# A change to a kernel

A Trainium2 kernel in Tile. Each change is traced through the code before it is run; then its result is given, and at the end why.

## The inputs

From the reference program:

~~~python
D_MODEL = 1024
BATCH = 1
SEQ = 1024
DEPTH = 2
N_A_LAYERS = DEPTH // 2
N_B_LAYERS = DEPTH - N_A_LAYERS
MLSTM_HEADS = 8
MLSTM_QK_DIM = D_MODEL // 2 // MLSTM_HEADS
MLSTM_V_DIM = D_MODEL // MLSTM_HEADS
MLSTM_CHUNK = 64
MLSTM_SPLITS = [MLSTM_HEADS * MLSTM_QK_DIM, MLSTM_HEADS * MLSTM_QK_DIM, MLSTM_HEADS * MLSTM_V_DIM,
                MLSTM_HEADS * MLSTM_V_DIM, MLSTM_HEADS, MLSTM_HEADS]
MLSTM_IN = sum(MLSTM_SPLITS)
FOX_HEADS = 16
FOX_HEAD_DIM = D_MODEL // FOX_HEADS
FOX_BLOCK = 128
D_FF = 2816
CONV_WIDTH = 3
EPS = 1e-6
kernel_name = 'hybrid_mlstm_fox_yoco_trunk'
_drawn_inputs = setup_inputs
def setup_inputs(seed: int = 0) -> dict:
    key = jax.random.key(seed)
    ks = jax.random.split(key, 24)
    D, H = D_MODEL, MLSTM_HEADS
    f32 = jnp.float32
    def nrm(k, shape, scale):
        return jax.random.normal(k, shape, f32) * scale
    def gain(k, shape):
        return 1.0 + 0.05 * jax.random.normal(k, shape, f32)
    x = jax.random.normal(ks[0], (BATCH, SEQ, D), f32)
    norm_mix_pre = gain(ks[1], (DEPTH, D))
    norm_mix_post = gain(ks[2], (DEPTH, D))
    norm_ffn_pre = gain(ks[3], (DEPTH, D))
    norm_ffn_post = gain(ks[4], (DEPTH, D))
    mlstm_w_in = nrm(ks[5], (N_A_LAYERS, D, MLSTM_IN), D ** -0.5)
    mlstm_b_gate = jnp.concatenate([
        nrm(ks[6], (N_A_LAYERS, H), 0.1),
        jax.random.uniform(ks[7], (N_A_LAYERS, H), f32, minval=3.0, maxval=6.0)], axis=-1)
    mlstm_norm = gain(ks[8], (N_A_LAYERS, H * MLSTM_V_DIM))
    mlstm_w_out = nrm(ks[9], (N_A_LAYERS, H * MLSTM_V_DIM, D), (H * MLSTM_V_DIM) ** -0.5)
    kv_norm = gain(ks[10], (D,))
    kv_w = nrm(ks[11], (D, 2 * D + FOX_HEADS), D ** -0.5)
    kv_b_f = jax.random.uniform(ks[12], (FOX_HEADS,), f32, minval=1.0, maxval=6.0)
    fox_w_qg = nrm(ks[13], (N_B_LAYERS, D, 2 * D), D ** -0.5)
    fox_w_out = nrm(ks[14], (N_B_LAYERS, D, D), D ** -0.5)
    ffn_w_up = nrm(ks[15], (DEPTH, D, 2 * D_FF), D ** -0.5)
    ffn_conv_w = nrm(ks[16], (DEPTH, CONV_WIDTH, 2 * D_FF), CONV_WIDTH ** -0.5)
    ffn_conv_b = nrm(ks[17], (DEPTH, 2 * D_FF), 0.02)
    ffn_w_down = nrm(ks[18], (DEPTH, D_FF, D), D_FF ** -0.5)
    return {'x': x, 'norm_mix_pre': norm_mix_pre, 'norm_mix_post': norm_mix_post,
            'norm_ffn_pre': norm_ffn_pre, 'norm_ffn_post': norm_ffn_post,
            'mlstm_w_in': mlstm_w_in, 'mlstm_b_gate': mlstm_b_gate, 'mlstm_norm': mlstm_norm,
            'mlstm_w_out': mlstm_w_out, 'kv_norm': kv_norm, 'kv_w': kv_w, 'kv_b_f': kv_b_f,
            'fox_w_qg': fox_w_qg, 'fox_w_out': fox_w_out, 'ffn_w_up': ffn_w_up,
            'ffn_conv_w': ffn_conv_w, 'ffn_conv_b': ffn_conv_b, 'ffn_w_down': ffn_w_down}
def setup_inputs(seed=0):
    import zlib
    import numpy as np
    out = dict(_drawn_inputs(seed))
    spreads = {}
    factors = {}
    for name, (base, spread) in spreads.items():
        noise = np.random.default_rng([zlib.crc32(name.encode()), seed]).standard_normal(out[name].shape)
        drawn = base * np.exp(spread * noise) if base else spread * noise
        out[name] = __import__('jax').numpy.asarray(drawn.astype(out[name].dtype))
    for name, factor in factors.items():
        out[name] = (out[name] * factor).astype(out[name].dtype)
    return out
~~~

## The kernel

This version passes the check below. Parts that the changes do not touch are left out, as marked.

~~~python
from contextlib import ExitStack
from functools import partial
import concourse.bass as bass
import concourse.tile as tile
from concourse import mybir
from concourse.masks import make_identity
from concourse._compat import with_exitstack
F32 = mybir.dt.float32
F32R = mybir.dt.float32r
BF16 = mybir.dt.bfloat16
I32 = mybir.dt.int32
AF = mybir.ActivationFunctionType
ALU = mybir.AluOpType
AX = mybir.AxisListType
PSUM = bass.MemoryType.PSUM
DRAM = bass.MemoryType.DRAM
P = 128
S = 1024
D = 1024
NT = S // P
ND = D // P
EPS = 1e-6
SEPS = 1e-3
NEG = -1e30
GUESS = float(0x5f3759df - (1 << 31))
NSLOT = 33
HOP = 120.0
PIECES = (8, 20, 26, 32, 38)
QUOTA = [(48, 56, 20, 20)] + [(33, 37, 33, 37)] * 6 + [(24, 24, 24, 24)]
WIDE = {14: 1032, 31: 1032, 0: 1088, 1: 1088, 2: 1088, 3: 1088, 15: 1088, 29: 1088}
class Core:
    def __init__(self, ctx, tc):
        self.tc = tc
        nc = self.nc = tc.nc
        self.arena = ctx.enter_context(tc.tile_pool(name="arena", bufs=1))
        c = self.const = ctx.enter_context(tc.tile_pool(name="const", bufs=1))
        self.dram = ctx.enter_context(tc.tile_pool(name="dram", bufs=1, space=DRAM))
        pp = ctx.enter_context(tc.tile_pool(name="psum", bufs=1, space=PSUM))
        self.ident = c.tile([P, P], F32, name="ident")
        make_identity(nc, self.ident)
        self.identb = c.tile([P, P], BF16, name="identb")
        nc.vector.tensor_copy(self.identb, self.ident)
        self.maskb = c.tile([P, P], BF16, name="maskb")
        nc.gpsimd.memset(self.maskb, 0.0)
        nc.gpsimd.affine_select(out=self.maskb, in_=self.maskb, pattern=[[-1, P]],
                                compare_op=ALU.is_ge, fill=NEG, base=0, channel_multiplier=1)
        self.xh = c.tile([P, ND, S], F32R, name="xh")
        self.xl = c.tile([P, ND, S], F32R, name="xl")
        self.eps = c.tile([P, 1], F32, name="eps")
        nc.gpsimd.memset(self.eps, EPS)
        self.junk = c.tile([P, 512], F32, name="junk")
        self.ring = c.tile([P, 64, 8], F32, name="ring")
        self.nring = 0
        self.slots = {}
        self.two = pp.tile([P, 1024], F32, name="two")
        self.b = [pp.tile([P, 512], F32, name=f"b{i}") for i in range(6)]
        self.count = {}
    def slot(self, i, dt):
        if self.slots.get(i, (None, None))[1] != dt:
            self.slots[i] = self.arena.tile([P, WIDE.get(i, 1024)], dt, tag=f"s{i}", name=f"s{i}"), dt
        return self.slots[i][0]
    def f(self, i, n=1024):
        return self.slot(i, F32)[:, :n]
    def r(self, i, n=1024):
        return self.slot(i, F32R)[:, :n]
    def wide(self, *banks):
        if not banks:
            return [(self.two, 0, 1024)]
        return [(self.b[i], 512 * n, 512 * n + 512) for n, i in enumerate(banks)]
    @staticmethod
    def at(wide, c, n=512):
        for v, lo, hi in wide:
            if lo <= c < hi:
                return v[:, c - lo:c - lo + n]
    def in_order(self):
        return self.tc.manual_schedule(engines={mybir.EngineType.PE})
    def turn(self, key, items):
        n = self.count.get(key, 0)
        self.count[key] = n + 1
        return items[n % len(items)]
    def bank(self, key, banks):
        i = self.turn(key, banks)
        return self.two[:, :512] if i < 0 else self.b[i]
    def stile(self, n):
        self.nring += 1
        return self.ring[:, self.nring % 64, :n]
    def rsqrt(self, v, h, n):
# ... lines 88 to 91 left out
        for _ in range(3):
# ... lines 93 to 98 left out
        return y
    def rms_scale(self, src, root=True):
        nc = self.nc
        ss, h = self.stile(1), self.stile(1)
        if not isinstance(src, list):
            src = [(src, 0, D)]
        for n, (part, a, b) in enumerate(src):
            acc = ss if n == 0 else self.stile(1)
            nc.scalar.activation(self.junk.bitcast(BF16)[:, a:b], part, AF.Square, accum_out=acc)
# ... lines 108 to 121 left out
    def split(self, hi, lo, src):
        self.nc.scalar.copy(hi, src)
        self.nc.vector.tensor_tensor(lo, src, hi, ALU.subtract)
    def transpose_split(self, h, hi, lo, banks):
        for b in range(2):
            tp = self.b[banks[b]].rearrange("p (d t) -> p d t", d=4)
            for d in range(4):
                e = 4 * b + d
                self.nc.tensor.transpose(tp[:, d], h[:, e * P:(e + 1) * P], self.ident)
            self.split(hi[:, 4 * b:4 * b + 4], lo[:, 4 * b:4 * b + 4], tp)
    def tail_a(self, z, y, res, t, gpost, store, root=True):
        nc = self.nc
        rs = self.rms_scale(y, root)
        for part, a, b in y if isinstance(y, list) else [(y, 0, D)]:
            nc.vector.scalar_tensor_tensor(z[:, a:b], part, rs, gpost[:, a:b], ALU.mult, ALU.mult)
        c = 608
        nc.gpsimd.tensor_tensor(res[:, c:], res[:, c:], z[:, c:], ALU.add)
        nc.vector.tensor_tensor(res[:, :c], res[:, :c], z[:, :c], ALU.add)
        nc.sync.dma_start(store[t * P:(t + 1) * P, :], res)
    def tail_b(self, h, z, g, root=True):
        rs = self.rms_scale(z, root)
        if g is None:
            self.nc.scalar.activation(h, z, AF.Copy, scale=rs)
        else:
            self.nc.vector.scalar_tensor_tensor(h, z, rs, g, ALU.mult, ALU.mult)
    def tail_c(self, h, t, banks):
        cols = slice(t * P, (t + 1) * P)
        self.transpose_split(h, self.xh[:, :, cols], self.xl[:, :, cols], banks)
    def bcast_row(self, tile_, row):
        self.nc.sync.dma_start(tile_, row.partition_broadcast(P))
    def load_w(self, w, ranges, gain, his, los, raws, later=None):
        nc = self.nc
        n = sum(b - a for a, b in ranges)
        nd = ND // len(his)
        wh, wl = [], []
        for j, (sh, sl, sr) in enumerate(zip(his, los, raws)):
            raw = self.f(sr, nd * n).rearrange("p (d c) -> p d c", d=nd)
            hi = self.r(sh, nd * n).rearrange("p (d c) -> p d c", d=nd)
            lo = self.r(sl, nd * n).rearrange("p (d c) -> p d c", d=nd)
            o = 0
            for a, b in ranges:
                nc.sync.dma_start(raw[:, :, o:o + b - a],
                                  w[j * nd * P:(j + 1) * nd * P, a:b].rearrange("(d p) c -> p d c", p=P))
                o += b - a
            todo = []
            if gain is not None:
                todo.append(partial(nc.gpsimd.tensor_tensor, raw, raw,
                                    gain[:, j * nd:j * nd + nd].unsqueeze(2).broadcast_to([P, nd, n]), ALU.mult))
            e = nd if later is None else 2
            todo += [partial(self.split, hi[:, i:i + e], lo[:, i:i + e], raw[:, i:i + e]) for i in range(0, nd, e)]
            if later is None:
                for do in todo:
                    do()
            else:
                later += todo
            wh += [hi[:, d] for d in range(nd)]
            wl += [lo[:, d] for d in range(nd)]
        return wh, wl
    def load_rows(self, w, d, gain, sh, sl, sr):
        nc = self.nc
        hi, lo, raw = self.r(sh), self.r(sl), self.f(sr)
        nc.sync.dma_start(raw, w[d * P:(d + 1) * P, :])
        if gain is None:
            self.split(hi, lo, raw)
        else:
            g = gain[:, d:d + 1]
            nc.scalar.activation(hi, raw, AF.Copy, scale=g)
            nc.vector.scalar_tensor_tensor(lo, raw, g, hi, ALU.mult, ALU.subtract)
        return hi, lo
    def acc(self, out, terms):
        n = len(terms)
        for i, (st, mv) in enumerate(terms):
            self.nc.tensor.matmul(out, st, mv, start=i == 0, stop=i == n - 1)
    def proj_T(self, ps, w, c, n=512):
        wh, wl = w
        cs = slice(c, c + n)
        self.acc(ps, [(st[d], mv[:, d, cs]) for d in range(ND)
                      for st, mv in ((wh, self.xh), (wh, self.xl), (wl, self.xh))])
    def proj(self, ps, t, w):
        wh, wl = w
        cols = slice(t * P, (t + 1) * P)
        self.acc(ps, [(st[:, d, cols], mv[d]) for d in range(ND)
                      for st, mv in ((self.xh, wh), (self.xh, wl), (self.xl, wh))])
    def out_steps(self, ps, t, w, k0, k1):
        cols = slice(t * P, (t + 1) * P)
        for kk in range(k0, k1):
            wh, wl = w[kk]
            sh, sl = self.xh[:, kk, cols], self.xl[:, kk, cols]
            for st, mv in ((sh, wh), (sh, wl), (sl, wh)):
                for c in (0, 512):
                    self.nc.tensor.matmul(self.at(ps, c), st, mv[:, c:c + 512],
                                          start=kk == 0 and st is sh and mv is wh, stop=kk == 7 and st is sl)
                yield
    def out_proj(self, ps, t, w, k0=0, k1=8):
        for _ in self.out_steps(ps, t, w, k0, k1):
            pass
    def log_sigmoid(self, z, n, tmp):
# ... lines 219 to 229 left out
        nc.vector.scalar_tensor_tensor(q, q, 1.0, s, ALU.add, ALU.mult)
        nc.vector.tensor_scalar(z, z, 0.0, None, ALU.min)
        nc.vector.scalar_tensor_tensor(z, q, -2.0, z, ALU.mult, ALU.add)
def conv_params(k, conv_w, conv_b, name, slot, i):
    nc = k.nc
    n = conv_b.shape[0] // P
    cp = k.const.tile([P, 4, n], F32, name=name)
    cr = k.f(slot, 512).rearrange("p (j c) -> p j c", j=4)[:n]
    nc.sync.dma_start(cr[:, 0:3], conv_w.rearrange("j (f p) -> f j p", p=P))
    nc.sync.dma_start(cr[:, 3], conv_b.rearrange("(f p) -> f p", p=P))
    ps = k.b[i][:, :4 * n].rearrange("p (j n) -> p j n", j=4)
    for j in range(4):
        nc.tensor.transpose(ps[:, j], cr[:, j], k.ident[:n, :n])
    nc.vector.tensor_copy(cp, ps)
    return cp
def mlstm(k, x, gpre, w_in, b_gate, hnorm, w_out, gpost, gnext, scr, x1, params, follow):
    nc = k.nc
    H = 8
# ... lines 248 to 255 left out
    k.bcast_row(bgb, b_gate)
    def v_tile(gi, t, w, n=256):
        ps = k.bank(*nat)[:, :n]
        k.proj(ps, t, w)
        s, j = k.turn("ve", [(s, j) for j in range(3) for s in (6, 7)])
        ve = k.f(s)[:, j * 258:(j + 1) * 258].rearrange("p (h e) -> p h e", h=2)
        nc.gpsimd.memset(ve[:, :, 128:129], 1.0)
        nc.scalar.copy(ve[:, :, 0:128], ps[:, 0:256].rearrange("p (h e) -> p h e", h=2))
        nc.sync.dma_start(scr["v"][t * P:(t + 1) * P, 2 * gi:2 * gi + 2, :], ve)
        if gi == 0:
            nc.vector.tensor_tensor(Gi[:, t], ps[:, 256:264], bgb[:, 0:8], ALU.add)
            nc.vector.tensor_tensor(Gf[:, t], ps[:, 264:272], bgb[:, 8:16], ALU.add)
    def v_weights(gi, his, los, raws):
        r = [(1024 + gi * 256, 1280 + gi * 256)]
        if gi == 0:
            r.append((3072, 3088))
        return k.load_w(w_in, r, None, his, los, raws)
    def o_tile(gi, t, w, *ring):
        ps = k.bank(*ring)[:, :256]
        k.proj(ps, t, w)
        j = k.turn("so", range(4))
        so = k.f(24)[:, j * 256:(j + 1) * 256]
        nc.scalar.activation(so, ps, AF.Tanh, scale=0.5)
        nc.gpsimd.tensor_scalar(so, so, 0.5, 0.5, ALU.mult, ALU.add)
        nc.sync.dma_start(scr["so"][t * P:(t + 1) * P, gi * 256:(gi + 1) * 256], so)
    def o_weights(gi, his, los, raws):
        return k.load_w(w_in, [(2048 + gi * 256, 2304 + gi * 256)], None, his, los, raws)
    def rows_of(src, slot, *banks):
        ps = k.wide(*banks)
        for t in range(NT):
            nc.tensor.transpose(k.at(ps, t * P, P)[:H], src[:, t, :], k.ident)
        r = k.f(slot)[:H]
        for part, a, b in ps:
            nc.vector.tensor_copy(r[:, a:b], part[:H])
        return r
    def chunked(r):
        return r.rearrange("h (c t) -> h c t", t=P)
# ... lines 293 to 341 left out
    gcols = k.const.tile([P, 3, NT, H], F32, name="gcols")
    cols = k.b[0][:, :3 * NT * H].rearrange("p (j c h) -> p j c h", j=3, c=NT)
# ... lines 344 to 347 left out
    decb = k.const.tile([P, 4, NT], F32, name="decb")
# ... lines 349 to 351 left out
    hn = k.const.tile([P, ND], F32, name="hn")
    nc.sync.dma_start(hn, hnorm.rearrange("(d p) -> p d", p=P))
    for gi, his, los, raws in ((2, (12, 13), (17, 18), (14, 16)), (3, (0, 1), (2, 3), (15, 29))):
# ... lines 355 to 358 left out
        sh, sl, sr = ((8, 10, 4), (9, 11, 5), (12, 17, 14), (13, 18, 16))[p]
# ... lines 360 to 377 left out
        sh, sl, sr = ((0, 2, 15), (1, 3, 29), (8, 10, 4), (9, 11, 5))[p]
# ... lines 379 to 391 left out
    def four(a):
        return a.rearrange("p (r t) -> p r t", r=4)
# ... lines 394 to 398 left out
        qk, qn = k.f((19, 20)[e]), k.f((21, 22)[e])
# ... lines 400 to 418 left out
    def scores(c, o):
        for j in range(2):
            sp = four(k.b[j])
            rows = slice(j * 64, (j + 1) * 64)
            for p in range(4):
                nc.tensor.matmul(sp[:, p], o["kc"][rows, p], o["qc"][rows, p], start=True, stop=True)
            nc.vector.tensor_tensor(pm[:, j], sp, o["rb"][:, j], ALU.mult)
    def update(c, o, ps):
# ... lines 427 to 431 left out
        for p in ps:
            U = k.b[p % 2]
# ... lines 434 to 475 left out
    def gate(c):
        nc.sync.dma_start(so, scr["so"][c * P:(c + 1) * P])
    def heads(c, num, rs):
        for p in range(4):
            for j in range(2):
                hd = 2 * p + j
                nc.vector.scalar_tensor_tensor(hs[:, hd * P:(hd + 1) * P], num[p, j][:, 0:128],
                                               rs[:, hd:hd + 1], so[:, hd * P:(hd + 1) * P], ALU.mult, ALU.mult)
        if 0 < c < NT - 1:
            gate(c + 1)
    def turn_heads(c):
        k.tail_c(hs, c, (2, 3))
    def turn_next(c):
        k.tail_c(k.f(28), c, (0, 1))
    w = []
    def out_weights(*slots):
        for ss in slots:
            w.append(k.load_rows(w_out, len(w), hn, *ss))
    def res_of(c):
        return k.f((24, 27)[c % 2])
    def project(c, between, cut=7):
        y = k.wide() if c < NT - 1 else k.wide(4, 5)
        nc.sync.dma_start(res_of(c), x[c * P:(c + 1) * P, :])
        k.out_proj(y, c, w, 0, cut)
        between()
        k.out_proj(y, c, w, cut, 8)
        k.tail_a(k.f(28), y, res_of(c), c, k.f(32), x1, False)
        k.tail_b(k.f(28), res_of(c), k.f(30), False)
# ... lines 504 to 514 left out
    def o2(*ts):
        for t in ts:
            o_tile(2, t, ow[2], "nat2", (-1, 5))
    def o3(*ts):
        for t in ts:
            o_tile(3, t, ow[3], "nat3", (-1,))
# ... lines 521 to 527 left out
        nd = numerators(0, cur)
# ... lines 529 to 536 left out
        nd = numerators(1, nxt)
# ... lines 538 to 549 left out
            def between():
                turn_heads(i)
                turn_next(i - 2)
# ... lines 553 to 557 left out
        for _ in range(12):
            next(follow)
        project(NT - 1, lambda: turn_next(NT - 2), 8)
        for _ in range(84):
            next(follow)
        turn_next(NT - 1)
def ffn(k, m, w_up, cps, layer, w_down, gpost, src, dst, follow):
    nc = k.nc
    NF = 22
    G = 2
    LAST = 4
    cp = cps[layer]
    seen = [0] * NT
    def yacc(t):
        return k.f(m["Y"][t])
    def cv():
        return k.f(k.turn("cv", m["C"]))
    def weights(f, part):
        col = part * NF + f
        sh, sl = m["W"][(2 * f + part) % 3]
        return k.load_w(w_up, [(col * P, (col + 1) * P)], None, (sh,), (sl,), (k.turn("raw", m["R"]),))
    us = [k.wide(2, 3), k.wide(4, 5)]
    def up(part, w, c, n):
        wh, wl = w
        cs = slice(c, c + n)
        for d in range(ND):
            for i, (st, mv) in enumerate(((wh, k.xh), (wh, k.xl), (wl, k.xh))):
                nc.tensor.matmul(k.at(us[part], c, n), st[d], mv[:, d, cs], start=d == 0 and i == 0 and c % 512 == 0,
                                 stop=d == ND - 1 and i == 2 and c + n in (512, S))
                yield
    def conv(f, part):
        col = part * NF + f
        u = us[part]
        y = cv()
        for v, a, b in u:
            nc.scalar.activation(y[:, a:b], v, AF.Identity, bias=cp[:, 3, col:col + 1], scale=cp[:, 2, col:col + 1])
        for j in (1, 2):
            for v, a, b in u:
                e = min(b + j, S)
                nc.vector.scalar_tensor_tensor(y[:, a + j:e], v[:, :e - a - j], cp[:, 2 - j, col:col + 1], y[:, a + j:e],
                                               ALU.mult, ALU.add)
        return y
    def wdown(f):
        sh, sl = m["W"][(2 * NF - 3 + f - (NF - 2)) % 3] if f >= NF - 2 else k.turn("wd", (m["D"][0:2], m["D"][2:4]))
        return k.load_rows(w_down, f, None, sh, sl, k.turn("raw", m["R"]))
    def act(f):
        return m["W"][(2 * NF - 1) % 3] if f == NF - 1 else k.turn("at", (m["A"][0:2], m["A"][2:4], m["A"][4:6]))
    def down(items, t, part=None, ps=None):
        cs = slice(t * P, (t + 1) * P)
        ps = ps or k.wide(*k.turn("y", ((), (0, 1))))
        for n, (ah, al, wh, wl) in enumerate(items):
# ... lines 609 to 627 left out
    for f in range(NF):
# ... lines 629 to 638 left out
        nc.vector.tensor_tensor(y, g, y, ALU.mult)
        sh, sl = act(f)
        ah, al = k.r(sh), k.r(sl)
        k.split(ah, al, y)
        if prev is not None:
            for t in range(NT):
                down(prev, t)
            prev = None
        cur.append((ah, al, *wdown(f)))
        if len(cur) == G and f < NF - LAST:
            prev, cur = cur, []
    gpb = k.f(m["G"])
    k.bcast_row(gpb, gpost)
    def finish(t):
        res = k.f(m["C"][t % 3])
        nc.sync.dma_start(res, src[t * P:(t + 1) * P, :])
        k.tail_a(yacc(t), yacc(t), res, t, gpb, dst)
        if follow is not None:
            k.tail_b(yacc(t), res, None)
    def turn(t):
        k.tail_c(yacc(t), t, (2, 3))
    with k.in_order():
        early = [down(cur, t, False) for t in range(2)]
        for t in range(NT):
            if t < 2:
                down(cur, t, True, early[t])
            else:
                down(cur, t)
            finish(t)
            if follow is not None and t >= 3:
                turn(t - 3)
            if follow is not None and t == 6:
                next(follow)
        if follow is not None:
            for x in (0, -5, 0, -6, 0, 0, -7):
                if x:
                    turn(-x)
                else:
                    next(follow)
def fox(k, kv_w, kv_b, w_qg, w_out, kv_norm, gpre, gpost, gnext, scr, src, dst, follow):
    nc, tc = k.nc, k.tc
    H = 16
    gains = k.const.tile([P, 2, ND], F32, name="gains")
    nc.sync.dma_start(gains[:, 0], kv_norm.rearrange("(d p) -> p d", p=P))
    nc.sync.dma_start(gains[:, 1], gpre.rearrange("(d p) -> p d", p=P))
    bfb = k.const.tile([P, H], F32, name="bfb")
    k.bcast_row(bfb, kv_b)
    F = k.const.tile([P, NT, H], F32, name="F")
    def v_weights(gi, his, los, raws):
        r = [(1024 + gi * 256, 1280 + gi * 256)]
        if gi == 0:
            r.append((2048, 2064))
        return k.load_w(kv_w, r, gains[:, 0], his, los, raws)
    def v_tile(gi, t, w, banks):
        n = 256 if gi else 272
        ps = k.bank("fnat%d" % len(banks), banks)[:, :n]
        k.proj(ps, t, w)
        s, j = k.turn("fve", ((28, 0), (30, 0), (28, 1), (30, 1)))
        vf = k.r(s)[:, j * 512:(j + 1) * 512]
        ve = vf.rearrange("p (a b e) -> p a b e", a=2, b=4)
        pv = ps[:, 0:256].rearrange("p (a b e) -> p a b e", a=2, b=2)
        nc.scalar.copy(ve[:, :, 0:4:3], pv)
        nc.vector.tensor_tensor(ve[:, :, 1:3], pv, ve[:, :, 0:4:3], ALU.subtract)
        nc.sync.dma_start(scr["v"][t * P:(t + 1) * P, gi * 512:(gi + 1) * 512], vf.bitcast(F32))
        if gi == 0:
            nc.vector.tensor_tensor(F[:, t], ps[:, 256:272], bfb, ALU.add)
    def v_group(gi, his, los, raws, banks, rows=()):
        w = v_weights(gi, his, los, raws)
        for t in range(NT):
            v_tile(gi, t, w, banks)
            if t % 2 and rows:
                rows.pop(0)()
    first_sets = ((4, 5), (8, 9))
    def weights(w_, col, gain, later=None):
        sh, sl = k.turn("pw", first_sets + ((8, 9), (10, 11)) * 11)
        return k.load_w(w_, [(col, col + P)], gain, (sh,), (sl,), (k.turn("pr", (6, 7)),), later)
    def proj(job, w):
        wh, wl = w
        outs = None
        for c in (0, 512):
            ps = k.bank("pj", (4, 5))
            cs = slice(c, c + 512)
            for d in range(ND):
                for i, (st, mv) in enumerate(((wh, k.xh), (wh, k.xl), (wl, k.xh))):
                    nc.tensor.matmul(ps, st[d], mv[:, d, cs], start=d == 0 and i == 0, stop=d == ND - 1 and i == 2)
                    if d == ND - 1 and i == 2:
                        outs = job(c, ps, outs)
                    yield
    def job_qk(p, dh, dl, scale):
        def done(c, ps, outs):
            if outs is None:
                sh, sl = k.turn("qk", ((17, 18), (12, 13)))
                outs = k.r(sh), k.r(sl)
            th, tl = outs
            cs = slice(c, c + 512)
            if scale is None:
                k.split(th[:, cs], tl[:, cs], ps)
            else:
                nc.scalar.activation(th[:, cs], ps, AF.Copy, scale=scale)
                nc.vector.scalar_tensor_tensor(tl[:, cs], ps, scale, th[:, cs], ALU.mult, ALU.subtract)
            if c:
                nc.sync.dma_start(dh[p * P:(p + 1) * P, :], th.bitcast(F32))
                nc.sync.dma_start(dl[p * P:(p + 1) * P, :], tl.bitcast(F32))
            return outs
        return done
    def gate():
        return k.f(32)
    def job_g(p):
        def done(c, ps, outs):
            cs = slice(c, c + 512)
            sg = gate()
            nc.scalar.activation(sg[:, cs], ps, AF.Tanh, scale=0.5)
            nc.gpsimd.tensor_scalar(sg[:, cs], sg[:, cs], 0.5, 0.5, ALU.mult, ALU.add)
        return done
    def of_k(p):
        return job_qk(p, scr["kh"], scr["kl"], None), kv_w, p * P, gains[:, 0]
    def of_q(p):
        return job_qk(p, scr["qh"], scr["ql"], 0.125), w_qg, p * P, gains[:, 1]
    def of_g(p):
        return job_g(p), w_qg, D + p * P, gains[:, 1]
    def steps(jobs):
        ahead = None
        for n, (job, w_, col, gain) in enumerate(jobs):
            w = ahead or weights(w_, col, gain)
            later = []
            ahead = weights(*jobs[n + 1][1:], later) if n + 1 < len(jobs) else None
            for i, _ in enumerate(proj(job, w)):
                if later and i in PIECES:
                    later.pop(0)()
                yield
    w0 = v_weights(0, (0, 1), (2, 3), (15, 29))
    yield
    for t in range(NT):
        v_tile(0, t, w0, (4, 5))
        yield
    v_group(1, (10, 11), (12, 13), (8, 9), (0, 1, -1))
    k.log_sigmoid(F.rearrange("p t h -> p (t h)"), NT * H, k.f(19))
    cps = k.wide(0, 1)
    for t in range(NT):
        nc.tensor.transpose(k.at(cps, t * P, P)[:H], F[:, t, :], k.ident)
    lf, ones, cR = k.f(20)[:H], k.f(21)[:H], k.f(22)[:H]
    for part, a, b in cps:
        nc.vector.tensor_copy(lf[:, a:b], part[:H])
    nc.gpsimd.memset(ones, 1.0)
    nc.vector.tensor_tensor_scan(cR, ones, lf, 0.0, ALU.mult, ALU.add)
    cref = k.stile(NT)[:H]
    nc.vector.tensor_copy(cref, cR.rearrange("h (c t) -> h c t", t=P)[:, :, 0])
    def bias_row(r):
        s = k.turn("be", ((23, 25, 26), (24, 27, 32)))
        e, eh, el = k.f(s[0])[:H], k.r(s[1])[:H], k.r(s[2])[:H]
        nc.vector.tensor_scalar(e, cR, -1.0, cref[:, r:r + 1], ALU.mult, ALU.add)
        k.split(eh, el, e)
        nc.sync.dma_start(scr["kb"][:, r, :], eh.bitcast(F32))
        nc.sync.dma_start(scr["kb"][:, 8 + r, :], el.bitcast(F32))
    oh = k.f(31)[:NT]
    nc.gpsimd.memset(oh, 1.0)
    nc.gpsimd.affine_select(out=oh.rearrange("r (a t) -> r a t", a=NT), in_=oh.rearrange("r (a t) -> r a t", a=NT),
                            pattern=[[1, NT], [0, P]], compare_op=ALU.is_equal, fill=0.0, base=0, channel_multiplier=-1)
    ohr = k.r(32)[:NT]
    nc.vector.tensor_copy(ohr, oh)
    for j in range(2):
        nc.sync.dma_start(scr["oh"][8 * j:8 * j + 8, :], ohr.bitcast(F32))
    rows = [partial(bias_row, r) for r in range(NT)]
    for _ in steps([of_k(0), of_q(0)]):
        pass
    v_group(2, (14, 16), (0, 1), (15, 29), (2, 3, -1), rows)
    v_group(3, (10, 11), (2, 3), (6, 7), (2, 3, -1), rows)
    def load(h):
        s = ((0, 1, 15, 29, 14), (2, 3, 4, 5, 16))[h % 2]
        K1, K2, Q1, Q2, V = k.r(s[0]), k.r(s[1])[:80], k.r(s[2]), k.r(s[3])[:80], k.r(s[4])
        r = slice(h * 64, (h + 1) * 64)
        for dst_, a, b in ((K1[0:64], scr["kh"][r], None), (K1[64:128], scr["kh"][r], None), (K2[0:64], scr["kl"][r], None),
                           (K2[64:80], scr["kb"][h], None), (Q1[0:64], scr["qh"][r], None), (Q1[64:128], scr["ql"][r], None),
                           (Q2[0:64], scr["qh"][r], None), (Q2[64:80], scr["oh"], None)):
            nc.sync.dma_start(dst_.bitcast(F32), a)
        nc.sync.dma_start(V.bitcast(F32).rearrange("p (j e) -> p j e", j=NT),
                          scr["v"][:, h * P:(h + 1) * P].rearrange("(j s) e -> s j e", s=P))
        return K1, K2, Q1, Q2, V.rearrange("p (j e) -> p j e", j=NT)
    pts = {}
    def scores(h, g, i4):
        K1, K2, Q1, Q2, _ = loaded[h]
        i = 4 * g + i4
        n = (i + 1) * P
        qs = slice(i * P, (i + 1) * P)
        ps = k.two if g else k.b[0]
        for a, (st, mv) in enumerate(((Q1, K1), (Q2, K2))):
            for c in range(0, n, 512):
                e = min(n, c + 512)
                nc.tensor.matmul(ps[:, c:e], st[:, qs], mv[:, c:e], start=a == 0, stop=a == 1 and e < n)
        nc.tensor.matmul(ps[:, n - P:n], k.identb, k.maskb, start=False, stop=True)
        nm, dn, rd = k.stile(1), k.stile(1), k.stile(1)
        nc.vector.tensor_reduce(nm, ps[:, :n], AX.X, ALU.max, negate=True)
        pt = k.f(19 + i4) if g else k.f(23 + i4 // 2)[:, (i4 % 2) * 512:(i4 % 2) * 512 + 512]
        nc.scalar.activation(pt[:, :n], ps[:, :n], AF.Exp, bias=nm, accum_out=dn)
        nc.vector.reciprocal(rd, dn)
        nc.gpsimd.tensor_scalar(pt[:, :n], pt[:, :n], rd, 1.0, ALU.mult, ALU.mult)
        pts[g, i4] = pt
    def spread(g, j):
        i0 = max(j - 4 * g, 0)
        tp = k.bank("T", (2, 3))
        for i in range(i0, 4):
            nc.tensor.transpose(tp[:, i * P:(i + 1) * P], pts[g, i][:, j * P:(j + 1) * P], k.ident)
        tt = k.r(k.turn("PT", (25, 26, 27, 28)))
        th, tl = tt[:, :512], tt[:, 512:]
        k.split(th[:, i0 * P:], tl[:, i0 * P:], tp[:, i0 * P:])
        return th[:, i0 * P:], tl[:, i0 * P:]
    def values(h, g, j, t2):
        O = k.b[1]
        n = 4 * g + 4
        i0 = max(j - 4 * g, 0)
        for a, m in enumerate(t2):
            nc.tensor.matmul(O[:, i0 * P:], loaded[h][4][:, j], m, start=j == 0 and a == 0, stop=j == n - 1 and a == 1)
        if j == n - 1:
            odd = h % 2
            hi = slice(64 * odd, 64 * odd + 64)
            lo = slice(64 - 64 * odd, 128 - 64 * odd)
            gs = slice(g * 512, (g + 1) * 512)
            nc.scalar.copy(k.junk[hi], O[lo])
            nc.vector.tensor_tensor(out_of(h // 2)[hi, gs], O[hi], k.junk[hi], ALU.add)
    def out_of(p):
        return k.f((30, 31)[p % 2])
    def finish(p, g=None):
        oP, sg = out_of(p), gate()
        if p < 7:
            nc.gpsimd.tensor_tensor(oP, oP, sg, ALU.mult)
            nc.sync.dma_start(scr["o"][:, p, :], oP)
        else:
            gs = slice(g * 512, (g + 1) * 512)
            nc.gpsimd.tensor_tensor(oP[:, gs], oP[:, gs], sg[:, gs], ALU.mult)
            k.split(k.xh[:, 7, gs], k.xl[:, 7, gs], oP[:, gs])
    w = []
    def out_weights(*slots):
        for ss in slots:
            w.append(k.load_rows(w_out, len(w), None, *ss, k.turn("pr", (6, 7))))
    def gather(t):
        cs = slice(t * P, (t + 1) * P)
        ot = k.f((29, 14)[t % 2], 896).rearrange("p (q t) -> p q t", t=P)
        nc.sync.dma_start(ot, scr["o"][:, :, cs])
        k.split(k.xh[:, 0:7, cs], k.xl[:, 0:7, cs], ot)
    def y_of(t):
        return k.wide(*((4, 5), ())[t % 2])
    def closing():
        out_weights((12, 13), (17, 18), (8, 9), (10, 11))
        gather(0)
        for n in range(4):
            yield from k.out_steps(y_of(0), 0, w, n, n + 1)
    COL = 1 / 2.4
    jobs = []
    for p in range(8):
        jobs += ([of_k(p + 1), of_q(p + 1)] if p < 7 else []) + ([of_g(p - 1)] if p else [])
    jobs.append(of_g(7))
    fill = steps(jobs)
    NFILL = 48 * len(jobs)
    close = closing()
    loaded = {0: load(0), 1: load(1)}
    now, budget, filled, done = 0.0, 0, 0, 0
    busy = {"dve": 0.0, "act": 0.0, "pool": 0.0}
    free = [0.0, 0.0]
    tfree = [0.0, 0.0]
    ofree = 0.0
    pready = {}
    su, vu, tj, vj = [0, 0], 0, 0, 0
    spreads = {}
    def use(eng, ready, ns):
        busy[eng] = max(busy[eng], ready + HOP) + ns
        return busy[eng]
    def filler():
        nonlocal filled, budget, now
        next(fill)
        filled += 1
        budget -= 1
        now += 512 * COL
        if filled % 24 == 0:
            use("dve", use("act", now, 500), 600)
        if filled % 48 - 1 in PIECES[1:]:
            use("dve", use("act", now, 300), 330)
    with k.in_order():
        while vu < 32 or filled < NFILL:
            c = []
            for g in range(2):
                h, i = divmod(su[g], 4)
                if h in loaded and (vu > 2 * h + g - 2 or vu == 2 * h + g - 2 and tj > 4 * g + i):
                    c.append((free[g], 3 + h + h + g))
            if su[vu % 2] >= 4 * (vu // 2) + 4:
                nj = 4 * (vu % 2) + 4
                if vj < tj:
                    r = spreads[vj][1]
                    c.append((max(r, ofree) if vj == 0 else r, 1))
                if tj < nj and tj - vj < 3:
                    c.append((max(pready[vu], tfree[tj % 2]), 2))
            ready = [x for x in c if x[0] <= now]
            g_next = min(144 * done + 336, 1008) if done < 7 else NFILL
            if not ready and (budget > 0 or not c) and filled < min(NFILL, g_next + 23):
                filler()
            elif not ready and filled == NFILL and min(su) >= 60 and next(close, 1) is None:
                now += 2 * 512 * COL
            else:
                r, kind = min(ready, key=lambda x: x[1]) if ready else min(c)
                now = max(now, r)
                if kind > 2:
                    h, g = divmod(kind - 3, 2)
                    si = su[g] % 4
                    if si == 0:
                        budget += QUOTA[h // 2][2 * (h % 2) + g]
                    scores(h, g, si)
                    n = (4 * g + si + 1) * P
                    now += 2 * n * COL + 53
                    free[g] = use("act", use("dve", now, 60 + n * 1.04), 280 + n * 0.84) + HOP
                    pready[2 * h + g] = use("pool", use("dve", free[g], 80), 60 + n * 1.2) + HOP
                    su[g] += 1
                elif kind == 1:
                    h, g = divmod(vu, 2)
                    w_ = 512 - max(vj - 4 * g, 0) * P
                    values(h, g, vj, spreads[vj][0])
                    now += 2 * w_ * COL
                    vj += 1
                    if vj == nj:
                        ofree = use("dve", use("act", now, 500), 600) + HOP
                        vu, tj, vj = vu + 1, 0, 0
                else:
                    h, g = divmod(vu, 2)
                    w_ = 512 - max(tj - 4 * g, 0) * P
                    t2 = spread(g, tj)
                    now += 2 * w_ * COL
                    hi_ = use("act", now, 60 + 0.84 * w_) + HOP
                    lo_ = use("dve", hi_, 70 + 1.04 * w_) + HOP
                    spreads[tj] = (t2, max(hi_, lo_ - w_ * COL))
                    tfree[tj % 2] = lo_
                    tj += 1
            for h in range(2, 16):
                if h not in loaded and vu > 2 * (h - 2) + 1 and (h % 2 or filled >= 144 * (h // 2) - (48 if h == 2 else 96)):
                    loaded[h] = load(h)
            while done < 7 and vu > 4 * done + 3 and filled >= min(144 * done + 240, 1008):
                finish(done)
                done += 1
        for g in range(2):
            finish(7, g)
        for _ in close:
            pass
        gather(1)
        out_weights((0, 1), (2, 3), (4, 5), (15, 16))
        gpb, gnb = k.f(23), k.f(24)
        k.bcast_row(gpb, gpost)
        k.bcast_row(gnb, gnext)
        k.out_proj(y_of(0), 0, w, 4, 7)
        k.out_proj(y_of(1), 1, w, 0, 7)
        def z_of(t):
            return k.f((21, 22)[t % 2])
        def turn(t):
            k.tail_c(z_of(t), t, (0, 1))
        for t in range(NT):
            res = k.f((19, 20)[t % 2])
            nc.sync.dma_start(res, src[t * P:(t + 1) * P])
            y = y_of(t)
            if t > 2:
                k.out_proj(y, t, w, 0, 4)
                turn(t - 2)
                k.out_proj(y, t, w, 4, 8)
            elif t == 2:
                k.out_proj(y, t, w)
                turn(0)
            else:
                k.out_proj(y, t, w, 7, 8)
            if t + 2 < NT:
                gather(t + 2)
            k.tail_a(z_of(t), y, res, t, gpb, dst)
            k.tail_b(z_of(t), res, gnb)
        next(follow)
        for _ in range(12):
            next(follow)
        turn(6)
        for _ in range(84):
            next(follow)
        turn(7)
@with_exitstack
def hybrid_trunk_kernel(ctx: ExitStack, tc: tile.TileContext, x, norm_mix_pre, norm_mix_post, norm_ffn_pre,
                        norm_ffn_post, mlstm_w_in, mlstm_b_gate, mlstm_norm, mlstm_w_out, kv_norm, kv_w, kv_b_f,
                        fox_w_qg, fox_w_out, ffn_w_up, ffn_conv_w, ffn_conv_b, ffn_w_down, out):
    k = Core(ctx, tc)
# ... lines 1018 to 1020 left out
    def scratch(name, shape, dt=F32):
        return k.dram.tile(shape, dt, name=name)
# ... lines 1023 to 1025 left out
    ms = {"v": scratch("m_v", [S, 8, 129]), "so": scratch("m_so", [S, D]), "q": scratch("m_q", [4, P, S]),
          "qi": scratch("m_qi", [4, P, S]), "k": scratch("m_k", [4, P, S]), "kn": scratch("m_kn", [S, 4, P]),
          "R": scratch("m_R", [8, S]), "wi": scratch("m_wi", [8, S]), "dec": scratch("m_dec", [8, NT])}
    fs = {"v": scratch("f_v", [S, 16 * P]), "kh": scratch("f_kh", [D, S]), "kl": scratch("f_kl", [D, S]),
          "qh": scratch("f_qh", [D, S]), "ql": scratch("f_ql", [D, S]), "kb": scratch("f_kb", [16, 16, S]),
          "oh": scratch("f_oh", [16, S]), "o": scratch("f_o", [P, 7, S])}
    cps = []
    def params():
        for i in range(2):
            cps.append(conv_params(k, ffn_conv_w[i], ffn_conv_b[i], f"cp{i}", 21 + i, i))
    def finish(*streams):
        for g in streams:
            for _ in g:
                pass
# ... lines 1040 to 1050 left out
_INS = ['x', 'norm_mix_pre', 'norm_mix_post', 'norm_ffn_pre', 'norm_ffn_post', 'mlstm_w_in', 'mlstm_b_gate',
        'mlstm_norm', 'mlstm_w_out', 'kv_norm', 'kv_w', 'kv_b_f', 'fox_w_qg', 'fox_w_out', 'ffn_w_up',
        'ffn_conv_w', 'ffn_conv_b', 'ffn_w_down']
_OUTS = [((1, 1024, 1024), 'float32')]
def kernel(**inputs):
# ... lines 1056 to 1062 left out
    for name in _INS:
        a = _np.ascontiguousarray(inputs[name])
        arrays[f"in_{name}_dram"] = a
        args.append(nc.dram_tensor(f"in_{name}_dram", a.shape, _mybir.dt.from_np(a.dtype), kind="ExternalInput").ap())
    for i, (shape, dtype) in enumerate(_OUTS):
        dt = _mybir.dt.from_np(_np.dtype(dtype))
        args.append(nc.dram_tensor(f"out_{i}_dram", shape, dt, kind="ExternalOutput").ap())
# ... lines 1070 to 1075 left out
~~~

## The check

Each version is built for the chip and then run in the instruction-level simulator with its race detector on. The run must end, and the outputs must be finite and agree with the reference within bounds. A version can fail by a data race, a semaphore race, a deadlock, NaN or inf, wrong values, a read of memory that it has not written, or a refusal by the build. The simulator fills memory that was never written with NaN and refuses most reads of bytes that still belong to an earlier tile. Tile gives a tile its slot at its first write; tiles of one tag take their slots in the order in which the code first writes them, while other ready work may be reordered; a deadlock over slots is found when the kernel is built. The race detector takes semaphore waits and drains, with what follows from them, as order. Queue order serves between TensorE's matmuls and transposes, except in the row-tile case below; on another engine it does not order a compute instruction's write after an earlier compute instruction's read, whatever the distance. It also counts as data races, when nothing orders them, two engines on one PSUM bank and 32-partition quadrant, reads included; two matmuls from different row tiles of one tiling mode into one bank and quadrant; and two Pool instructions in which different Q7 cores both read or both write the same 16 partitions, the cores being counted from each operand's start partition. A wait on an engine's compute instruction covers its earlier compute instructions. Most reads of SBUF or PSUM bytes last written under another tensor's name are refused, padding included.

## Change 1, to the kernel above

~~~diff
--- before.py
+++ after.py
@@ -25,8 +25,9 @@
 GUESS = float(0x5f3759df - (1 << 31))
 NSLOT = 33
 HOP = 120.0
-PIECES = (8, 20, 26, 32, 38)
-QUOTA = [(48, 56, 20, 20)] + [(33, 37, 33, 37)] * 6 + [(24, 24, 24, 24)]
+PIECES = {5: (8, 20, 26, 32, 38), 10: (6, 8, 17, 21, 25, 29, 33, 37, 41, 45)}
+QUOTA = [(24, 26, 24, 26)] + [(35, 38, 35, 38)] * 6 + [(38, 38, 38, 38)]
+HURRY = True
 WIDE = {14: 1032, 31: 1032, 0: 1088, 1: 1088, 2: 1088, 3: 1088, 15: 1088, 29: 1088}
 class Core:
     def __init__(self, ctx, tc):
@@ -153,7 +154,7 @@
         nc = self.nc
         n = sum(b - a for a, b in ranges)
         nd = ND // len(his)
-        wh, wl = [], []
+        wh, wl, first, todo = [], [], [], []
         for j, (sh, sl, sr) in enumerate(zip(his, los, raws)):
             raw = self.f(sr, nd * n).rearrange("p (d c) -> p d c", d=nd)
             hi = self.r(sh, nd * n).rearrange("p (d c) -> p d c", d=nd)
@@ -163,19 +164,19 @@
                 nc.sync.dma_start(raw[:, :, o:o + b - a],
                                   w[j * nd * P:(j + 1) * nd * P, a:b].rearrange("(d p) c -> p d c", p=P))
                 o += b - a
-            todo = []
             if gain is not None:
-                todo.append(partial(nc.gpsimd.tensor_tensor, raw, raw,
+                first.append(partial(nc.gpsimd.tensor_tensor, raw, raw,
                                     gain[:, j * nd:j * nd + nd].unsqueeze(2).broadcast_to([P, nd, n]), ALU.mult))
-            e = nd if later is None else 2
+            e = nd if later is None else 256 // n
             todo += [partial(self.split, hi[:, i:i + e], lo[:, i:i + e], raw[:, i:i + e]) for i in range(0, nd, e)]
             if later is None:
-                for do in todo:
+                for do in first + todo:
                     do()
-            else:
-                later += todo
+                first, todo = [], []
             wh += [hi[:, d] for d in range(nd)]
             wl += [lo[:, d] for d in range(nd)]
+        if later is not None:
+            later += first + todo
         return wh, wl
     def load_rows(self, w, d, gain, sh, sl, sr):
         nc = self.nc
@@ -684,16 +685,18 @@
     bfb = k.const.tile([P, H], F32, name="bfb")
     k.bcast_row(bfb, kv_b)
     F = k.const.tile([P, NT, H], F32, name="F")
-    def v_weights(gi, his, los, raws):
+    def v_weights(gi, his, los, raws, later=None):
         r = [(1024 + gi * 256, 1280 + gi * 256)]
         if gi == 0:
             r.append((2048, 2064))
-        return k.load_w(kv_w, r, gains[:, 0], his, los, raws)
+        return k.load_w(kv_w, r, gains[:, 0], his, los, raws, later)
     def v_tile(gi, t, w, banks):
         n = 256 if gi else 272
         ps = k.bank("fnat%d" % len(banks), banks)[:, :n]
         k.proj(ps, t, w)
-        s, j = k.turn("fve", ((28, 0), (30, 0), (28, 1), (30, 1)))
+        v_split(gi, t, ps, k.turn("fve", (28, 30)))
+    def v_split(gi, t, ps, s):
+        j = k.turn("fvh%d" % s, (0, 1))
         vf = k.r(s)[:, j * 512:(j + 1) * 512]
         ve = vf.rearrange("p (a b e) -> p a b e", a=2, b=4)
         pv = ps[:, 0:256].rearrange("p (a b e) -> p a b e", a=2, b=2)
@@ -706,11 +709,12 @@
         w = v_weights(gi, his, los, raws)
         for t in range(NT):
             v_tile(gi, t, w, banks)
-            if t % 2 and rows:
+            if rows:
                 rows.pop(0)()
-    first_sets = ((4, 5), (8, 9))
+    def next_set():
+        return k.turn("pw", ((4, 5), (8, 9)) + ((8, 9), (10, 11), (12, 13)) * 8)
     def weights(w_, col, gain, later=None):
-        sh, sl = k.turn("pw", first_sets + ((8, 9), (10, 11)) * 11)
+        sh, sl = next_set()
         return k.load_w(w_, [(col, col + P)], gain, (sh,), (sl,), (k.turn("pr", (6, 7)),), later)
     def proj(job, w):
         wh, wl = w
@@ -724,11 +728,25 @@
                     if d == ND - 1 and i == 2:
                         outs = job(c, ps, outs)
                     yield
+    def v_ahead(gi, later=None):
+        (h0, l0), (h1, l1) = next_set(), next_set()
+        return v_weights(gi, (h0, h1), (l0, l1), (6, 7), later)
+    def v_steps(gi, w):
+        wh, wl = w
+        for t in range(NT):
+            ps = k.bank("pj", (4, 5))[:, :256]
+            cols = slice(t * P, (t + 1) * P)
+            for d in range(ND):
+                for i, (st, mv) in enumerate(((k.xh, wh), (k.xh, wl), (k.xl, wh))):
+                    nc.tensor.matmul(ps, st[:, d, cols], mv[d], start=d == 0 and i == 0, stop=d == ND - 1 and i == 2)
+                    if d == ND - 1 and i == 2:
+                        v_split(gi, t, ps, k.turn("fvs", (17, 18)))
+                    if (3 * d + i) % 2:
+                        yield
     def job_qk(p, dh, dl, scale):
         def done(c, ps, outs):
             if outs is None:
-                sh, sl = k.turn("qk", ((17, 18), (12, 13)))
-                outs = k.r(sh), k.r(sl)
+                outs = k.r(17), k.r(18)
             th, tl = outs
             cs = slice(c, c + 512)
             if scale is None:
@@ -750,22 +768,28 @@
             nc.scalar.activation(sg[:, cs], ps, AF.Tanh, scale=0.5)
             nc.gpsimd.tensor_scalar(sg[:, cs], sg[:, cs], 0.5, 0.5, ALU.mult, ALU.add)
         return done
+    def of(kind, p, job, w_, col, gain):
+        return (kind, p), partial(weights, w_, col, gain), partial(proj, job)
     def of_k(p):
-        return job_qk(p, scr["kh"], scr["kl"], None), kv_w, p * P, gains[:, 0]
+        return of("k", p, job_qk(p, scr["kh"], scr["kl"], None), kv_w, p * P, gains[:, 0])
     def of_q(p):
-        return job_qk(p, scr["qh"], scr["ql"], 0.125), w_qg, p * P, gains[:, 1]
+        return of("q", p, job_qk(p, scr["qh"], scr["ql"], 0.125), w_qg, p * P, gains[:, 1])
     def of_g(p):
-        return job_g(p), w_qg, D + p * P, gains[:, 1]
+        return of("g", p, job_g(p), w_qg, D + p * P, gains[:, 1])
+    def of_v(gi):
+        return ("v", gi), partial(v_ahead, gi), partial(v_steps, gi)
     def steps(jobs):
         ahead = None
-        for n, (job, w_, col, gain) in enumerate(jobs):
-            w = ahead or weights(w_, col, gain)
+        for n, (name, load_, run) in enumerate(jobs):
+            w = ahead or load_()
             later = []
-            ahead = weights(*jobs[n + 1][1:], later) if n + 1 < len(jobs) else None
-            for i, _ in enumerate(proj(job, w)):
-                if later and i in PIECES:
+            ahead = jobs[n + 1][1](later) if n + 1 < len(jobs) else None
+            places = PIECES[len(later)] if later else ()
+            for i, _ in enumerate(run(w)):
+                piece = i in places
+                if piece:
                     later.pop(0)()
-                yield
+                yield name, i + 1, piece
     w0 = v_weights(0, (0, 1), (2, 3), (15, 29))
     yield
     for t in range(NT):
@@ -802,7 +826,6 @@
     for _ in steps([of_k(0), of_q(0)]):
         pass
     v_group(2, (14, 16), (0, 1), (15, 29), (2, 3, -1), rows)
-    v_group(3, (10, 11), (2, 3), (6, 7), (2, 3, -1), rows)
     def load(h):
         s = ((0, 1, 15, 29, 14), (2, 3, 4, 5, 16))[h % 2]
         K1, K2, Q1, Q2, V = k.r(s[0]), k.r(s[1])[:80], k.r(s[2]), k.r(s[3])[:80], k.r(s[4])
@@ -878,20 +901,21 @@
     def y_of(t):
         return k.wide(*((4, 5), ())[t % 2])
     def closing():
-        out_weights((12, 13), (17, 18), (8, 9), (10, 11))
+        out_weights((12, 13), (17, 18), (8, 9), (10, 11), (0, 1))
         gather(0)
-        for n in range(4):
+        for n in range(5):
             yield from k.out_steps(y_of(0), 0, w, n, n + 1)
     COL = 1 / 2.4
     jobs = []
     for p in range(8):
-        jobs += ([of_k(p + 1), of_q(p + 1)] if p < 7 else []) + ([of_g(p - 1)] if p else [])
+        jobs += ([of_v(3)] if p == 5 else []) + ([of_k(p + 1), of_q(p + 1)] if p < 7 else []) + ([of_g(p - 1)] if p else [])
     jobs.append(of_g(7))
+    ends = [name for name, _, _ in jobs]
     fill = steps(jobs)
-    NFILL = 48 * len(jobs)
     close = closing()
     loaded = {0: load(0), 1: load(1)}
-    now, budget, filled, done = 0.0, 0, 0, 0
+    now, budget, done = 0.0, 0, 0
+    gone = {}
     busy = {"dve": 0.0, "act": 0.0, "pool": 0.0}
     free = [0.0, 0.0]
     tfree = [0.0, 0.0]
@@ -899,21 +923,36 @@
     pready = {}
     su, vu, tj, vj = [0, 0], 0, 0, 0
     spreads = {}
+    def size(name):
+        return 96 if name[0] == "v" else 48
+    def over(kind, p):
+        return gone.get((kind, p), 0) == size((kind, p))
     def use(eng, ready, ns):
         busy[eng] = max(busy[eng], ready + HOP) + ns
         return busy[eng]
     def filler():
-        nonlocal filled, budget, now
-        next(fill)
-        filled += 1
+        nonlocal budget, now
+        name, n, piece = next(fill)
+        gone[name] = n
+        if n == size(name):
+            ends.pop(0)
         budget -= 1
         now += 512 * COL
-        if filled % 24 == 0:
+        if name[0] == "v":
+            if n % 12 == 0:
+                use("dve", use("act", now, 270), 330)
+        elif n % 24 == 0:
             use("dve", use("act", now, 500), 600)
-        if filled % 48 - 1 in PIECES[1:]:
+        if piece:
             use("dve", use("act", now, 300), 330)
+    def may_fill():
+        if not ends:
+            return False
+        kind, p = ends[0]
+        return kind != "g" or done >= p or gone.get(ends[0], 0) < 23
+    after_fill = False
     with k.in_order():
-        while vu < 32 or filled < NFILL:
+        while vu < 32 or ends:
             c = []
             for g in range(2):
                 h, i = divmod(su[g], 4)
@@ -921,18 +960,21 @@
                     c.append((free[g], 3 + h + h + g))
             if su[vu % 2] >= 4 * (vu // 2) + 4:
                 nj = 4 * (vu % 2) + 4
-                if vj < tj:
+                if vj < tj and (vj < nj - 1 or done >= vu // 4 - 1):
                     r = spreads[vj][1]
                     c.append((max(r, ofree) if vj == 0 else r, 1))
                 if tj < nj and tj - vj < 3:
                     c.append((max(pready[vu], tfree[tj % 2]), 2))
             ready = [x for x in c if x[0] <= now]
-            g_next = min(144 * done + 336, 1008) if done < 7 else NFILL
-            if not ready and (budget > 0 or not c) and filled < min(NFILL, g_next + 23):
+            hurry = not after_fill and len(loaded) < 16 and vu >= 2 * len(loaded) - 4 and not over("q", len(loaded) // 2)
+            hurry = HURRY and hurry and may_fill()
+            if hurry or not ready and (budget > 0 or not c) and may_fill():
                 filler()
-            elif not ready and filled == NFILL and min(su) >= 60 and next(close, 1) is None:
+                after_fill = True
+            elif not ready and not ends and min(su) >= 60 and next(close, 1) is None:
                 now += 2 * 512 * COL
             else:
+                after_fill = False
                 r, kind = min(ready, key=lambda x: x[1]) if ready else min(c)
                 now = max(now, r)
                 if kind > 2:
@@ -966,9 +1008,9 @@
                     tfree[tj % 2] = lo_
                     tj += 1
             for h in range(2, 16):
-                if h not in loaded and vu > 2 * (h - 2) + 1 and (h % 2 or filled >= 144 * (h // 2) - (48 if h == 2 else 96)):
+                if h not in loaded and vu > 2 * (h - 2) + 1 and over("k", h // 2) and over("q", h // 2) and (h < 12 or over("v", 3)):
                     loaded[h] = load(h)
-            while done < 7 and vu > 4 * done + 3 and filled >= min(144 * done + 240, 1008):
+            while done < 7 and vu > 4 * done + 3 and over("g", done):
                 finish(done)
                 done += 1
         for g in range(2):
@@ -976,11 +1018,11 @@
         for _ in close:
             pass
         gather(1)
-        out_weights((0, 1), (2, 3), (4, 5), (15, 16))
+        out_weights((2, 3), (4, 5), (15, 16))
         gpb, gnb = k.f(23), k.f(24)
         k.bcast_row(gpb, gpost)
         k.bcast_row(gnb, gnext)
-        k.out_proj(y_of(0), 0, w, 4, 7)
+        k.out_proj(y_of(0), 0, w, 5, 7)
         k.out_proj(y_of(1), 1, w, 0, 7)
         def z_of(t):
             return k.f((21, 22)[t % 2])
~~~

### Trace

1. The diff, hunk by hunk.
- Constants: `PIECES` becomes a dict keyed 5 and 10, `QUOTA` changes, `HURRY` is new.
- `load_w`: `first` (gain multiplies) and `todo` (splits) are separated, `e = 256 // n` when deferred, and both halves are joined after the loop over `j`.
- `v_weights` takes `later`. `v_tile` hands its evacuation to `v_split`, with slots 28/30 and half `j` from "fvh".
- `v_group` pops one row per tile. `next_set` cycles (8,9),(10,11),(12,13).
- New `v_ahead` (raws 6, 7) and `v_steps` (banks 4, 5; stage slots 17, 18). `job_qk` keeps only 17, 18.
- Jobs become named tuples and `steps` yields (name, i+1, piece).
- The `v_group(3, ...)` call goes; `of_v(3)` joins the fill jobs at p == 5.
- Closing loads five weight rows, (0,1) included. Counters `filled`/`NFILL` become `gone`/`ends`; gates on load, finish and the last value are rewritten.

2. `load_w`. With `later is None`, each `j` runs `first + todo` and then resets both, so the order is the old one. Deferred with n = 128: one raw, one gain, `e` = 2, four splits, 5 pieces. Deferred with n = 256: two raws of 4 x 256, two gains, `e` = 1, eight splits, 10 pieces. `PIECES` has exactly 5 and 10 places, the last at 38 and 45, inside 48 steps. The gains are pieces 0 and 1, so raw is scaled before any split. All pieces are issued before the weights' first matmul.

3. The set cycle. The list has 2 + 24 = 26 entries. k0 and q0 take entries 0 and 1. The fill takes 2 for p=0, 3 each for p=1..4 (14), 2+3 at p=5 (19), 3 at p=6 (22), g6 and g7 (24). Total 26, so no wrap. v3 takes entries 16 and 17: (12,13) and (8,9). It is loaded during g3, entry 15, (10,11); q5 at entry 14, (8,9), has issued all its matmuls. k6 at entry 18 is (10,11), loaded during v3, after g3. q6 is (12,13), loaded during k6, after v3. No set is overwritten before its last reader is issued, and every use is F32R, so no stale handle arises.

4. Do raws 6 and 7 collide? g3's own raw was consumed by piece 38 of q5. v3's two raws are consumed by step 45 of g3. k6's raw load comes at v3's start. They do not collide.

5. `v_steps`. Per tile there are 24 matmuls, indices 0..23, with a yield on odd ones: 12 yields, 96 over eight tiles, equal to `size(("v", 3))`. Index 23 is odd and `v_split` precedes its yield, so `over("v", 3)` means all eight stores are issued. Each group starts with `start` on its own bank and banks alternate 4, 5, so a `first_mm` clear reaches no open group. The Trainium skill's PSUM page states that clear covers the bank by the written quadrants. Bank reuse waits on the ACT copy and the DVE subtract through Tile's tracked dependencies.

6. `v_split` staging. s alternates 17, 18 and each has its own half counter: (17,0),(18,0),(17,1),(18,1). Each 512-column half is filled: `ve[:, :, 0:4:3]` by ACT, `1:3` by DVE. k and q results share tiles 17/18 under the same F32R name; the earlier DMA and, on tile 17, the earlier DVE read of the high part must be awaited, and both are earlier in the code. In the prologue `fve` yields 28, 30 with halves 0,0,1,1 as before. The F columns are read only for gi == 0 from the 272-wide bank.

7. Who writes heads 12..15 of `scr["v"]` before `load` reads them? `v_split(3, ...)` writes columns 1536:2048, four heads of 128. `load` for h >= 12 requires `over("v", 3)`, plus `over("k", h // 2)` and `over("q", h // 2)`. Closed. The rows of `scr["kb"]`: eight tiles in group 2 pop all eight `bias_row` calls, so dropping group 3 loses none.

8. The gate, slot 32. `job_g` writes it at step 24. `may_fill` allows g p past 23 steps only if `done >= p`: at 22 a step brings it to 23, then it stops. So `finish(p-1)` has read the gate first. `finish(p)` needs `over("g", p)`, so it reads the full gate.

9. `out_of`, two buffers. The final value of pair p writes the buffer of p-2. The new guard `done >= vu // 4 - 1` requires `finish(p-2)`. Closed; this replaces the old cap on `filled`.

10. Can the Python loop reach `min(c)` with `c` empty? If a last value is held, `done` is p-2 and vu >= 4p, so the missing piece is g(p-2), which `may_fill` permits, as are jobs in front of it. If g q is stuck at 23, finish(q-1) waits on vu >= 4q; k and q through q+2 are issued already, and `done` = q-1 satisfies the value guard for pairs up to q-1. Work therefore remains. With vu = 32, g7 needs `done` = 7, given by g6. No dead end.

11. Closing. `not ends` requires g7 complete, hence `done` = 7, so `gather(0)` finds all seven planes of `scr["o"]`. Could rows loaded in slots 0, 1 overwrite live K1/K2 of head 14? `min(su) >= 60` means head 14's scores in both halves are issued, and values read only V, slot 14. (8..13) and (17,18) are free since every job is over; banks 4, 5 likewise. Steps run kk 0..4, then `out_proj(..., 5, 7)`, then 7..8: each kk once, `start` only at kk 0. Rows: 5 + 3 = 8, with (2,3),(4,5),(15,16) written after the loop.

12. Schedule changes. `QUOTA`, `HURRY` and the timing model only reorder emission. Scores still wait on `tj > 4 * g + i` before overwriting a probability tile, and loads on `vu > 2 * (h - 2) + 1`. With PE in order, each wait points to an earlier instruction in the code, so no cycle is built.

13. Operands. The new matmuls take F32R [128,128] and [128,256] operands, 1 KiB of one bank. The gain multiplies on GpSimd touch only SBUF, the raws and `gains`, across all partitions, so cores keep their own slices. No slot grows. The callers in the left-out lines of `hybrid_trunk_kernel` see an unchanged `fox` signature and the same leading yields.

14. Weighing: no fault was found. The riskiest new access is the early overwrite of slots 0 and 1, closed by `min(su) >= 60` with `not ends`; next is the late write of v group 3, closed by `over("v", 3)`. The forecast is a pass.

Verdict before the run: it passes the check (chance of passing: 90 in 100).

### Result

The version passed the check.

## Why change 1 passed

A near version produced NaN or inf:

~~~text
NonfiniteError: f_kb_108 has 8192 nan elements, 50%
~~~

From that version to this one:

~~~diff
--- before.py
+++ after.py
@@ -710,5 +710,5 @@
         for t in range(NT):
             v_tile(gi, t, w, banks)
-            if t % 2 and rows:
+            if rows:
                 rows.pop(0)()
     def next_set():
~~~

The easiest place to break is the forget-gate bias in `scr["kb"]`. `rows` holds eight calls of `bias_row`, one per query tile; each call writes two of the 16 rows for all 16 heads, `[:, r, :]` and `[:, 8 + r, :]`. The older kernel popped a row only on odd tiles, four in group 2 and four more in `v_group(3, ...)`. Change 1 takes that second call away and gives group 3 to the fill through `of_v(3)`, which pops no rows. All eight must then come from group 2, and `if rows:` does that: eight tiles, eight pops, before `load(0)` is written.

The near version differs only in `if t % 2 and rows:`. Group 2 then pops at t = 1, 3, 5, 7, so `bias_row` runs for r = 0 to 3. Rows 0 to 3 and 8 to 11 are written; rows 4 to 7 and 12 to 15 never are. `load` reads `scr["kb"][h]`, 16 × 1024 = 16384 elements, of which 8 × 1024 = 8192 were never written: the message's 8192 and 50% in `f_kb_108`. That the read is one head's slice in `load` is likely; the message names only the tensor, the count and the share. The rule, that memory never written holds NaN, comes from the check's text.

On a chip. No chip run of this version is shown, and a pass in the simulator leaves that open.

The trace in hindsight. The forecast was right. Step 7 decided it: "eight tiles in group 2 pop all eight `bias_row` calls, so dropping group 3 loses none". The near run shows what happens when that count falls to four. No step's conclusion is false, but one remark in step 9 is: the guard on the last value does not replace the old cap on `filled`. That cap held back the gate job, and `may_fill` of step 8 replaces it; the guard on the last value is new. The pass settles, for the simulator, the set cycle of step 3, the gates of steps 8 to 10 and the early rows in slots 0 and 1 of step 11. Step 14 ranked those slots as the riskiest access and did not list the row count, although step 7 had closed it. Step 13 set aside the left-out lines of `hybrid_trunk_kernel` on the unchanged signature and yields; the pass agrees.

To carry over. When a change removes a loop that also drained a side list, as `v_group(3, ...)` drained `rows`, count the pops left against the length of the list and against the rows a later load reads.
